# A change to a kernel

A Trainium2 kernel in raw Bass. Each change is traced through the code before it is run; then its result is given, and at the end why.

## The inputs

From the reference program:

~~~python
D_MODEL = 1024
BATCH = 1
SEQ = 512
DEPTH = 1
N_MIXERS = 2
N_META = 16
FOX_HEADS = 16
FOX_HEAD_DIM = D_MODEL // FOX_HEADS
FOX_Q_BLOCK = 128
HGRN_EXPAND = 128
HGRN_HEADS = D_MODEL // HGRN_EXPAND
HGRN_DK = HGRN_EXPAND
HGRN_DV = D_MODEL // HGRN_HEADS
HGRN_CHUNK = 64
FFN_HIDDEN = -(-8 * D_MODEL // (3 * 256)) * 256
N_FOX = (DEPTH + N_MIXERS - 1) // N_MIXERS
N_HGRN = DEPTH // N_MIXERS
EPS = 1e-6
CHUNK = 64
D_CONV = D_MODEL
CONV_K = 31
SSM_EXPAND = 2
D_INNER = SSM_EXPAND * D_MODEL
SSM_HEADDIM = 64
SSM_HEADS = D_INNER // SSM_HEADDIM
SSM_GROUPS = 4
SSM_HPG = SSM_HEADS // SSM_GROUPS
SSM_STATE = 128
SSM_CONV_K = 4
N_BRANCHES = 2
IN_GLU = 2 * D_CONV
IN_Z = D_INNER
IN_XBC = D_INNER + 2 * SSM_GROUPS * SSM_STATE
IN_DT = SSM_HEADS
IN_GATE = N_BRANCHES * D_MODEL
D_IN_PROJ = IN_GLU + IN_Z + IN_XBC + IN_DT + IN_GATE
MOE_GROUPS = 8
MOE_EXPERTS_PER_GROUP = 8
N_EXPERTS = MOE_GROUPS * MOE_EXPERTS_PER_GROUP
MOE_TOP_K = 2
D_FF_EXPERT = D_MODEL // 2
def setup_inputs(seed=0):
    out = dict(first_inputs(seed))
    for name, value in second_inputs(seed + 1).items():
        if name != "x":
            out[name + "_2"] = value
    return out
def setup_inputs(seed=0):
    import zlib
    import numpy as np
    out = dict(_drawn_inputs(seed))
    spreads = {}
    factors = {'attn_norm': 6.557,
     'ffn_norm': 3.544,
     'fox_q_norm': 8.0,
     'fox_k_norm': 8.0,
     'b_ada_2': 2.958,
     'norm1_g_2': 7.913,
     'cv_dw_b_2': 8.0,
     'cv_ln_g_2': 8.0,
     'cv_ln_b_2': 8.0,
     'ssm_conv_b_2': 8.0,
     'd_skip_2': 168.803,
     'ssm_norm_g_2': 8.0,
     'norm2_g_2': 6.317,
     'b_grp_2': 8.0,
     'b_er_2': 8.0,
     'final_g_2': 23.86}
    for name, (base, spread) in spreads.items():
        noise = np.random.default_rng([zlib.crc32(name.encode()), seed]).standard_normal(out[name].shape)
        drawn = base * np.exp(spread * noise) if base else spread * noise
        out[name] = jnp.asarray(drawn.astype(out[name].dtype))
    for name, factor in factors.items():
        out[name] = (out[name] * factor).astype(out[name].dtype)
    return out
~~~

## The kernel

This version passes the check below. Parts that the changes do not touch are left out, as marked.

~~~python
from collections import namedtuple
from contextlib import ExitStack
import numpy as np
import concourse.bass as bass
from concourse import mybir
F32 = mybir.dt.float32
U32 = mybir.dt.uint32
I32 = mybir.dt.int32
F32R = mybir.dt.float32r
ALU = mybir.AluOpType
ACT = mybir.ActivationFunctionType
AX = mybir.AxisListType.X
# ... lines 13 to 18 left out
NE = 64
# ... lines 20 to 24 left out
CONST_COLS = [("ident", 128), ("ones", 128), ("bones", 128), ("ustrict", 128), ("cmask", 128), ("smask", 128),
              ("iota8", 8), ("iota64", 64), ("tok", 4), ("eps", 1), ("sel4", 1), ("sel16", 16), ("half", 1), ("val", 8), ("one_eps", 2), ("eps2", 1), ("halves", 2)]
# ... lines 27 to 33 left out
        out[name] = (at, n)
        at += n
    return out, at
CO, CN = offsets(CONST_COLS)
PO, PN = offsets(PARAM_COLS)
NG = 6
HALVES = [(0, 12), (12, 10)]
SEGL = [(0, 512), (512, 16)]
SEGT = [(0, 512)]
DMA_SEMS = ["const", "in0", "in1", "in2", "in3", "param", "ol", "c_d", "nck0", "nck1", "w0", "w1", "xa0", "xa1", "xa2", "xb0", "xb1", "xb2",
            "spill", "sgs0", "sgs1", "yspill", "ysp0", "ysp1", "y01", "ymix", "sgb", "x2b", "rw", "n2d0", "n2d1", "scat",
            "xg0", "xg1", "yo0", "yo1", "g2", "g2b", "acs_d", "ab0", "ab1", "ab2", "out"]
SEMS = ["sq", "sq_used", "dg", "lo_p", "lo_d", "hn", "hnm", "hn_hi", "sc", "gr_hi", "gr_lo", "gr_used",
# ... lines 47 to 53 stand in the diff
SLOT_OF = (1, 0, 2)
Use = namedtuple("Use", "bank n full free ap")
Split = namedtuple("Split", "hi lo ready")
Gran = namedtuple("Gran", "load cols nk raw_at")
Load = namedtuple("Load", "parts slot value")
class Banks:
    def __init__(self, ps, full, free):
        self.ps, self.full, self.free = ps, full, free
        self.turn, self.count, self.uses = 0, [0] * 8, {}
    def take(self, *key, bank=None, skip=()):
        if bank is None:
            while self.turn % 8 in skip:
                self.turn += 1
# ... lines 67 to 75 left out
        self.engine, self.seen = engine, {}
    def wait_ge(self, sem, value):
        if self.seen.get(id(sem), 0) < value:
            self.seen[id(sem)] = value
            self.engine.wait_ge(sem, value)
class Count:
    def __init__(self, sem):
        self.sem, self.n = sem, 0
    def next(self):
        self.n += 1
        return self.sem
# ... lines 87 to 109 left out
    before, after = (sum(n for at, n in GATE_STEPS.items() if at < end) // 8 for end in (m, m + 1))
# ... lines 111 to 122 left out
def bank_table(ps):
# ... lines 124 to 146 left out
        for tt in range(4):
# ... lines 148 to 159 left out
    ps.before = list(ps.count)
# ... lines 161 to 169 left out
    ps.turn = 0
# ... lines 171 to 174 left out
    for half, (k0, nk) in enumerate(HALVES):
# ... lines 176 to 204 left out
    for tt in range(4):
# ... lines 206 to 270 left out
    for tt in range(4):
        t("lg", tt)
    held = {ps("lg", tt).bank for tt in range(4)}
    for nt in range(2, 8):
        t("mo", nt, skip=held)
        if nt in (5, 6):
            for tt in (0, 1) if nt == 5 else (2, 3):
                t("tok", tt, 0, skip=held)
    t("n2", skip=held)
    for tt in range(4):
        t("tok", tt, 1, skip=held)
    t("pos")
    t("list")
    t("rowl", bank=ps.turn % 8)
    t("ov")
    def gather(q):
        t("mx", q, 0)
        t("mx", q, 1)
# ... lines 289 to 298 stand in the diff
            t("mh", NE - 1)
        if n >= 2:
            t("my", n - 2)
    for tt in range(4):
        for half in range(2):
            t("sum", tt, half, bank=(4 + 2 * tt + half) % 8)
def weight_table(a, RG, RR, wf, wdt, sem):
    loads, grans, filled = [], [], [0, 0]
    def load(*parts):
        slot = len(loads) % 2
        ap = RG[:, slot * WC:(slot + 1) * WC]
        out = []
        for off, (nk, n), src in parts:
            out.append((ap[:, off:off + nk * n].rearrange("p (k n) -> p k n", k=nk), src))
        filled[slot] += 16 * (len(out) if loads else 2)
        loads.append(Load(out, sem[f"w{slot}"], filled[slot]))
# ... lines 315 to 321 left out
    def rows(w, c0):
        ap = load((0, (8, 512), wrows(w, 0, 8, c0, 512))).rearrange("p (k n) -> p k n", k=8)
        for j in range(4):
            grans.append((len(loads) - 1, ap[:, 2 * j:2 * j + 2, :]))
# ... lines 326 to 349 left out
    rows(fw, 2048)
    rows(fw, 2560)
# ... lines 352 to 372 left out
        for half in range(2):
# ... lines 374 to 418 left out
    for half, (k0, nk) in enumerate(HALVES):
# ... lines 420 to 446 left out
def build_program(nc, a):
    with ExitStack() as ctx:
        sem = {n: ctx.enter_context(nc.semaphore(n)) for n in DMA_SEMS + SEMS}
        osem = {n: ctx.enter_context(nc.semaphore("o_" + n)) for n in LOOP_SEMS}
        full = [ctx.enter_context(nc.semaphore(f"full{b}")) for b in range(8)]
        free = [ctx.enter_context(nc.semaphore(f"free{b}")) for b in range(8)]
        parts = {}
        for name, off, n in [(f"r{off}", off, n) for off, n in PARTS_AT] + [("ring_r", 32768 + 2 * WC, 2 * WC), *((f"expert{i}", 12288 + 3 * WC * i, 3 * WC) for i in range(3))]:
            with ExitStack() as under:
                if off:
                    under.enter_context(nc.sbuf_tensor("before_" + name, [128, off], F32))
                parts[name] = under.enter_context(nc.sbuf_tensor(name, [128, n], F32 if name.startswith("expert") else F32R))
        A = ctx.enter_context(nc.sbuf_tensor("arena", [128, 32768], F32))
# ... lines 460 to 462 left out
        SCR = ctx.enter_context(nc.sbuf_tensor("scr", [128, 1640], F32))
        CBM = ctx.enter_context(nc.sbuf_tensor("cbm", [128, 512], F32))
        ST = ctx.enter_context(nc.sbuf_tensor("stat", [128, 16], F32))
        PS = ctx.enter_context(nc.psum_tensor("ps", [128, 8, 512], F32))
        RR = parts["ring_r"]
        PSF = PS[:, :, :].rearrange("p a b -> p (a b)")
        ps = Banks(PS, full, free)
# ... lines 470 to 479 left out
        def view(off, *dims):
            v = A[:, off:off + int(np.prod(dims))]
            if len(dims) == 2:
                v = v.rearrange("p (a b) -> p a b", a=dims[0])
            return v
# ... lines 485 to 494 left out
        TMP = [SCR[:, 0:528], SCR[:, 528:1056]]
        RST = SCR[:, 1056:1584]
        ACC = RST
        MEAN = CBM[:, :]
        SC = SCR[:, 1584:1592]
        MOD = SCR[:, 1592:1640]
        ADAP = view(30080, 1, 512)[:, 0, :]
        hT = view(0, 8, L)
# ... lines 503 to 506 left out
        kT, v = view(8448, 8, L), view(13696, 4, D)
        vm = view(31184, 1, D)[:, 0, :]
        SEL8 = A[:, 32208:32336]
        qT = view(17792, 8, T)
        oH, oL = parts_at(8448, 8)[:, :, 0:T], parts_at(17792, 8)
        FL = view(23872, 4, L)[0:16]
        cT = FL[:, 0, :]
        NCK = [view(21888 + 1824 * i, 2, 912) for i in range(2)]
        PB = [(SCR, 0), (A, 1056), (A, 0)]
        PT = [view(12672, 2, 512), view(2112, 2, 512)]
        PF = [A[:, 25536 + 128 * i:25664 + 128 * i] for i in range(2)]
        PTM = A[:, 3136:3648]
        GB = [A[:, 3648:4160], A[:, 32240:32752], A[:, 30080:30592], SCR[:, 1056:1568]]
# ... lines 520 to 526 left out
        x2 = view(28672, 8, T)
        n1H, n1L = parts_at(0, 8), parts_at(4096, 8)
        UW = T + 30
        u_rows, cv = view(8192, 8, UW), view(12528, 8, T)
        cvH, cvL = parts_at(8192, 8), parts_at(12528, 8)
        ymix = view(28672, 8, T)
        Bf, Cf, Bt = view(18432, 4, T), view(20480, 4, T), view(22528, 4, 512)
        RAW = [A[:, at:at + 515] for at in (24576, 25092, 16640)] + [SCR[:, 0:515]]
        DT = view(25632, 4, T)[0:32]
        dtT, acsT = DT[:, 0, :], DT[:, 2, :]
        ALOG = P("alog", 0, 32)
        TK = view(27680, 5, 128)
        SGS = [A[:, 17408 + 512 * i:17920 + 512 * i] for i in range(2)]
        xsf, xdt, yT = view(8192, 4, T), view(10240, 4, 512), view(28672, 8, T)
# ... lines 541 to 544 left out
        MB = [view(12288, 2, 512), view(17408, 2, 512), view(26656, 2, 512)]
        CB2 = cols(CBM[:, :], 1).broadcast_to([128, 2, 512])
        ymix2, x2b, y01, SG = view(24576, 8, T), view(0, 8, T), view(8192, 8, T), view(20480, 8, T)
        yH, yL = [parts_at(12288, 8), parts_at(4096, 8)], [parts_at(8192, 8), parts_at(28672, 8)]
        mH, mL = parts_at(16384, 8), parts_at(24576, 8)
        RW = cols(SCR[:, 0:576], 8)
        RWG, RBC = view(9584, 8, 72), A[:, 10608:10680]
        SH2, SC2 = MOD[:, 24:32], SC
        LG = view(8768, 4, 72)
        gmax, gidx, emax, eidx, eg, el8 = (view(9088 + o, 4, 8) for o in (0, 32, 64, 96, 128, 200))
        s1, s2, gp, tmp1, tmp2 = (view(9248 + 4 * i, 4, 1) for i in (0, 1, 2, 5, 6))
        msel, OHS = view(9328, 4, 64), view(10096, 4, 64)
        msel_gx = msel.rearrange("p t (g x) -> p t g x", g=8)
        OH = [view(9584 + 256 * i, 4, 64) for i in range(2)]
        placed = cols(SCR[:, 1056:1312], 4)
        NB, INC, VV = (A[:, 10352 + 64 * i:10416 + 64 * i] for i in range(3))
        KEEP = CBM[:, 0:64]
        WK = [cols(KEEP[:, 4 * i:4 * i + 4], 4) for i in range(2)]
        SLOTU = CBM[:, 80:88].bitcast(U32)
        IDX, IDX2 = (cols(CBM[:, at:at + 32].bitcast(U32), 4) for at in (320, 352))
        TOKROW, YROW = CBM[:, 88:120].bitcast(U32), CBM[:, 256:320].bitcast(U32)
# ... lines 566 to 578 stand in the diff
        SL = [view(10752 + 256 * i, 4, 64) for i in range(2)]
        OXG, OXT = XG[0][0:BLK, :], view(2048, 8, BLK)
        G2, FG = SCR[:, 0:512], A[:, 11264:12288]
        GATE0 = cols(SCR[:, 512:1024], 4)
        SS = KEEP[:, 16:20]
        Y = [[A[:, 12288 + 2048 * tt + 1024 * i:12288 + 2048 * tt + 1024 * (i + 1)] for i in range(2)] for tt in range(4)]
        OUT = [A[:, 20480 + 1024 * tt:20480 + 1024 * (tt + 1)] for tt in range(4)]
        def nck(p):
            return NCK[p % 2]
        def head_row(m, hh):
            x, at = PB[m % 3]
            n = 128 * (m % 4 + 1)
            return x[:, at + 512 - n:at + 528] if hh == 0 else x[:, at + 528:at + 544 + n]
# ... lines 592 to 610 left out
        def per_head(row, c, g):
            at = c * 32 + 8 * g
            return TK[:, row, at:at + 8].rearrange("p (h d) -> p h d", d=1).broadcast_to([128, 8, 64])
        def pick(n, h, m):
            return C("ident", 0, n)[:, h:h + 1].broadcast_to([n, m])
# ... lines 616 to 653 left out
        def expert_load(n, *whats):
            slot = SLOT_OF[n % 3]
            lo, hi = AT[whats[0]], AT[whats[-1]] + WC
            name = f"xa{slot}" if whats == ("w2",) else f"xb{slot}"
# ... lines 658 to 660 left out
            expert_loads.append((n, whats, EX[slot][:, lo:hi], a["wx"][n][:, lo:hi], sem[name]))
        first = [("w3", 0), ("w2", 2)]
        for what, n in (first[::-1] if len(loads) % 2 else first) + [("w1", 0), ("w3", 1), ("w2", 1), ("w1", 1), ("w2", 0), ("w1", 2), ("w3", 2)]:
            expert_load(n, what)
        for n in range(3, NE + 2):
            if n < NE - 1:
                expert_load(n, "w1", "w3")
            if n == NE - 2:
                expert_load(NE - 1, "w1", "w3")
# ... lines 670 to 680 left out
        XM = Split(mH, mL, lambda k: (sem["m_lo"], k + 1))
# ... lines 682 to 689 left out
        def pe(e):
# ... lines 691 to 697 left out
            def tile(out, X, use, k0=0, first=True, last=True, between={}):
                t, wh, wl = granule()
                nk = wh.shape[1]
                if first:
                    w.wait_ge(use.free, use.n)
                for k in range(nk):
# ... lines 704 to 706 left out
                    e.matmul(out, wh[:, k, :], X.hi[:, k0 + k, :], start=first and k == 0, stop=False)
# ... lines 708 to 713 left out
            def pair(uses, X, k0=0, first=True, last=True):
                gs = [granule() for _ in uses]
                nk = gs[0][1].shape[1]
                if first:
                    for use in uses:
                        w.wait_ge(use.free, use.n)
                for k in range(nk):
                    w.wait_ge(*X.ready(k0 + k))
                    for use, (_, wh, wl) in zip(uses, gs):
                        e.matmul(use.ap, wh[:, k, :], X.hi[:, k0 + k, :], start=first and k == 0, stop=False)
# ... lines 724 to 730 left out
            def fill(n, *key):
                u = ps(*key)
                w.wait_ge(u.free, u.n)
                filler(u.ap[0:64, 0:256], n)
# ... lines 735 to 771 left out
            def meta(u, ld, raw):
                w.wait_ge(loads[ld].slot, loads[ld].value)
# ... lines 774 to 779 left out
            def head_norm(stage, j):
                i = norm_at(stage, j)[0]
                if i is not None:
                    if (stage, j) == ("k", 7):
                        fill(3, "nm", i, 0)
# ... lines 785 to 790 left out
            fill(11, "x")
# ... lines 792 to 942 left out
            for half, (k0, nk) in enumerate(HALVES):
# ... lines 944 to 949 left out
                for c in range(4):
                    for j in range(2):
                        u = ps("fo", half, 2 * c + j)
                        for r in (0, 8):
                            tile(u.ap, XH[half], u, k0=r, first=r == 0, last=r == 8)
# ... lines 955 to 967 left out
            fill(2, *conv_tiles(0)[0])
# ... lines 969 to 1014 left out
            fill(4, "ln")
# ... lines 1016 to 1028 left out
            e.matmul(u.ap[:, 0:128], ident[:, 127:128].broadcast_to([128, 128]), TK[:, 1, :], start=True, stop=True).then_inc(u.full, 1)
# ... lines 1030 to 1121 left out
            for c in range(2):
                for r in (1, 0):
                    for j in range(4 if (c, r) == (0, 1) else 0, 4):
                        u = ps("so", 4 * c + j)
                        tile(u.ap, XY[r], u, first=r == 1, last=r == 0)
            def logits(k):
                w.wait_ge(sem["rwg"], 1)
# ... lines 1129 to 1136 left out
            def by_token(tt, half):
                u = ps("tok", tt, half)
# ... lines 1139 to 1143 left out
            for nt in range(8):
                whole("mo", nt, X=XM)
                if nt == 0:
# ... lines 1147 to 1149 left out
                    for k in range(8):
                        m = e.matmul(u.ap[:, 0:72], modcol(3, k).broadcast_to([128, 128]), RW[:, k, :], start=k == 0, stop=k == 7)
# ... lines 1152 to 1162 left out
            fill(6, "pos")
            u = ps("pos")
            w.wait_ge(sem["ohs"], 1)
            w.wait_ge(u.free, u.n)
            e.matmul(u.ap[:, 0:256], C("ustrict"), OHS.rearrange("p a b -> p (a b)"), start=True, stop=False)
            for k in range(3):
                m = e.matmul(u.ap[:, 64 * (k + 1):256], ones, OHS[:, k:k + 1, :].broadcast_to([128, 3 - k, 64]), start=False, stop=k == 2)
            m.then_inc(u.full, 1)
            u = ps("list")
            w.wait_ge(u.free, u.n)
            for k in range(4):
                e.matmul(u.ap[:, NE:2 * NE], ones, OHS[:, k, :], start=k == 0, stop=k == 3)
            fill(2, "rowl")
            def seated(u, j):
                for i in range(2):
                    w.wait_ge(sem["seat"], i + 1)
                    for tt in range(4):
                        for hh in range(2):
                            m = e.matmul(u.ap[64 * hh:64 * hh + 64, 0:NE], SEAT[:, i, tt, :], ASN[i][:, j, tt, :], start=i == 0 and tt == 0, stop=i == 1 and tt == 3)
                m.then_inc(u.full, 1)
            w.wait_ge(sem["asn"], 4)
            seated(u, 0)
# ... lines 1185 to 1194 stand in the diff
                    for j in range(4):
                        k = 4 * half + j
                        m = e.transpose(u.ap[:, j * 128:(j + 1) * 128], XG[i][:, k * 128:(k + 1) * 128], ident)
                    m.then_inc(u.full, 1)
            def hidden(ex):
                q, s = divmod(ex, 2)
                w1, s1_, n1_ = matrix("w1", ex)
                w3, s3_, n3_ = matrix("w3", ex)
                u = ps("mh", ex)
                w.wait_ge(u.free, u.n)
                w.wait_ge(s1_, n1_)
                for k in range(8):
# ... lines 1207 to 1213 stand in the diff
                m.then_inc(u.full, 1)
            def turn(ex):
                u, uh = ps("mt", ex), ps("mh", ex)
                w.wait_ge(uh.free, uh.n + 1)
                w.wait_ge(u.free, u.n)
                for j in range(4):
                    m = e.transpose(u.ap[:, j * 128:(j + 1) * 128], H13[ex % 2][:, j * 128:(j + 1) * 128], ident)
                m.then_inc(u.full, 1)
            def result(ex):
                w2, s2_, n2_ = matrix("w2", ex)
                u, ut = ps("my", ex), ps("mt", ex)
                w.wait_ge(s2_, n2_)
                w.wait_ge(ut.free, ut.n + 1)
                w.wait_ge(u.free, u.n)
                for k in range(4):
                    if ex == NE - 1:
                        w.wait_ge(sem[LAST_PARTS[k - 1]], 32) if k else w.wait_ge(s2_, n2_)
# ... lines 1231 to 1244 stand in the diff
                    w.wait_ge(u.free, u.n)
                    e.matmul(u.ap[0:1, 0:OVER], KEEP[:, 24:25], ident[:, 0:OVER], start=True, stop=True).then_inc(u.full, 1)
                if 1 <= n <= NE:
                    turn(n - 1)
                if n == NE - 2:
                    hidden(NE - 1)
                if n >= 2:
                    result(n - 2)
            def block(at, done):
                loop_wait(e, osem["gather"], done * 16)
                for k in range(8):
                    m = e.transpose(PS[:, 0, k * BLK:(k + 1) * BLK], OXG[:, k * 128:(k + 1) * 128], C("ident", 0, BLK)[:, 0:BLK])
# ... lines 1257 to 1273 left out
            def kept(tt):
                for half in range(2):
                    u, uh = ps("sum", tt, half), ps("tok", tt, half)
                    w.wait_ge(uh.free, uh.n + 1)
                    w.wait_ge(u.free, u.n)
                    e.matmul(u.ap, ident, h2t[:, tt, 512 * half:512 * half + 512], start=True, stop=False)
            def gated(tt):
                w.wait_ge(sem["wk"], 3)
# ... lines 1282 to 1292 left out
        def over_count(e):
            e.wait_ge(ps("ov").free, ps("ov").n + 1)
            e.wait_ge(sem["ovl"], 2)
# ... lines 1296 to 1306 left out
        def act(e):
            w = Once(e)
            t_next = [0]
            def split_to(last):
                while t_next[0] <= min(last, len(grans) - 1):
# ... lines 1312 to 1316 left out
                    else:
                        w.wait_ge(loads[ld].slot, 16 if t < 2 else loads[ld].value)
# ... lines 1319 to 1333 left out
            def root(u, name, nk, early=True):
                if name != "x":
                    w.wait_ge(sem["dg"], diags[name] - 1)
                if early:
                    e.activation(ST[:, 12:13], C("eps"), ACT.Sqrt)
                return evict(ST[:, 0:4], u, ACT.Sqrt, src=u.ap[:, 0:4], scale=1.0 / nk, bias=C("eps"))
# ... lines 1340 to 1367 left out
            e.activation(ST[:, 12:13], C("eps"), ACT.Sqrt)
# ... lines 1369 to 1379 left out
            evict(ST[0:NM, 4:5], u, ACT.Sqrt, src=u.ap[0:NM, 0:1], scale=1.0 / D, bias=C("eps", 0, NM))
# ... lines 1381 to 1384 left out
            e.activation(cols(SEL8, 8), cols(C("sel16"), 1).broadcast_to([128, 8, NM]), ACT.Copy).then_inc(sem["sc"], 1)
# ... lines 1386 to 1480 left out
            def squares_fin(k):
                square_after(ps("fo", 1, k), "fin", k, hT[:, k, NM:L])
                if k == 7:
                    e.activation(ST[:, 12:13], C("eps"), ACT.Sqrt)
# ... lines 1485 to 1505 left out
            e.activation(ST[:, 4:8], ST[:, 4:8], ACT.Sqrt, scale=1.0 / D, bias=C("eps2")).then_inc(ps("fin7").free, 1)
# ... lines 1507 to 1515 left out
            evict(ST[:, 8:12], u, ACT.Sqrt, src=u.ap[:, 0:4], scale=1.0 / D, bias=C("eps"))
# ... lines 1517 to 1676 left out
            def high_y(i):
                w.wait_ge(sem["yl"], 8 + i + 1)
                e.activation(yH[1][:, i, :], yT[:, i, :], ACT.Copy).then_inc(sem["y_hi"], 1)
# ... lines 1680 to 1701 left out
            for k in range(8):
                e.activation(yH[0][:, k, :], y01[:, k, :], ACT.Copy).then_inc(sem["y_hi"], 1)
            for c in range(2):
                for _ in range(8 if c else 5):
                    next_tile()
                for j in range(4):
                    nt = 4 * c + j
                    w.wait_ge(sem["mx"], nt + 1)
                    e.activation(mH[:, nt, :], ymix2[:, nt, :], ACT.Copy).then_inc(sem["m_hi"], 1)
            def by_token(tt, half):
                evict(h2t[:, tt, 512 * half:512 * half + 512], ps("tok", tt, half), ACT.Copy)
# ... lines 1713 to 1719 left out
            e.activation(ST[:, 12:13], C("eps"), ACT.Sqrt)
# ... lines 1721 to 1723 left out
            def row(tt, *halves):
                w.wait_ge(sem["nr"], 1)
                at = slice(512 * halves[0], 512 * halves[-1] + 512)
                for half in halves:
                    u = ps("tok", tt, half)
                    w.wait_ge(u.free, u.n + 1)
                return e.activation(n2t[tt][:, at], h2t[:, tt, at], ACT.Identity, scale=ST[:, tt:tt + 1])
            def kept(tt):
                w.wait_ge(sem["nrow"], tt + 1)
# ... lines 1733 to 1735 left out
            for tt in (0, 1):
                by_token(tt, 1)
                row(tt, 1).then_inc(sem["nrow"], 1)
# ... lines 1739 to 1741 left out
            for tt in (2, 3):
                row(tt, 0, 1).then_inc(sem["nrow"], 1)
                kept(tt)
            w.wait_ge(sem["rt_d"], 1)
            e.activation(eg, eg, ACT.Exp).then_inc(sem["rt_a"], 1)
            w.wait_ge(sem["rt_d"], 2)
            e.activation(eg, eg, ACT.Exp).then_inc(sem["rt_a"], 1)
# ... lines 1749 to 1755 left out
            for n in range(NE + 1):
                if n == 2:
                    w.wait_ge(sem["g2"], 16)
                    for i in range(2):
                        w.wait_ge(sem[f"n2d{i}"], 32)
                        at = 2 * D + 512 * i
                        e.dma_start(G2[64 * i:64 * i + 64, :], a["g2_d"][:, at:at + 512].broadcast_to([64, 512])).then_inc(sem["g2b"], 16)
                    e.dma_start(FG, a["final_g"].broadcast_to([128, D])).then_inc(sem["param"], 16)
                if n < NE:
# ... lines 1765 to 1777 left out
            e.activation(SS, C("tok"), ACT.Sqrt).then_inc(sem["fc_a"], 1)
# ... lines 1779 to 1791 left out
        def dve(e):
            w = Once(e)
            d = Count(sem["dve_c"])
            def last():
                w.wait_ge(d.sem, d.n)
# ... lines 1797 to 1801 left out
            def diagonal(r):
                return e.tensor_tensor(cols(RST[:, :T], 4), cols(ident, 1).broadcast_to([128, 4, 128]),
                                       r.rearrange("p (a b) -> p a b", b=1).broadcast_to([128, 4, 128]), ALU.mult).then_inc(sem["dg"], 1)
# ... lines 1805 to 1844 left out
            def ada(n):
                i, aw = ada_load[n]
                w.wait_ge(sem["sc"], 1)
                w.wait_ge(loads[i].slot, loads[i].value)
# ... lines 1849 to 1895 left out
            e.reciprocal(ST[:, 0:4], ST[:, 0:4]).then_inc(d.next(), 1)
            w.wait_ge(ps("xq").free, ps("xq").n + 1)
            e.reciprocal(ST[0:NM, 4:5], ST[0:NM, 4:5]).then_inc(d.next(), 1)
            last()
            diagonal(ST[:, 0:4])
            e.tensor_scalar(RST[0:NM, T:L], C("ident", 0, NM)[:, 0:NM], ST[0:NM, 4:5], None, ALU.mult).then_inc(sem["dg"], 1)
# ... lines 1902 to 1938 left out
            def forget_part(j):
# ... lines 1940 to 1945 left out
                if j == 7:
# ... lines 1947 to 1949 left out
                    e.tensor_tensor_scan(cT, C("ones", 0, 16)[:, 0:1].broadcast_to([16, L]), FL[:, 1, :], 0.0, ALU.mult, ALU.subtract).then_inc(sem["cscan"], 1)
# ... lines 1951 to 1968 left out
            for m in range(32 + 3):
# ... lines 1970 to 1994 left out
                if 1 <= m < 33:
# ... lines 1996 to 2001 left out
                    e.tensor_tensor(cols(PF[i % 2][:, at], 2), cols(prefix(m - 1), 2),
                                    SUM[:, 2 * m - 2:2 * m].rearrange("p (a b) -> p a b", b=1).broadcast_to([128, 2, NM]), ALU.mult).then_inc(sem["pfx"], 1)
# ... lines 2004 to 2033 left out
            e.reciprocal(ST[:, 0:4], ST[:, 0:4]).then_inc(d.next(), 1)
            last()
            diagonal(ST[:, 0:4])
# ... lines 2037 to 2080 left out
            e.tensor_copy(ST[:, 4:8], u.ap[:, 0:4]).then_inc(d.next(), 1)
            last()
            w.wait_ge(u7.full, u7.n + 1)
            e.tensor_tensor(ST[:, 4:8], ST[:, 4:8], u7.ap[:, 0:4], ALU.add).then_inc(u.free, 1)
            r = factors(u7, ub, ST[:, 4:8])
# ... lines 2086 to 2101 left out
            e.reciprocal(ST[:, 8:12], ST[:, 8:12]).then_inc(d.next(), 1)
# ... lines 2103 to 2186 left out
            r = factors(ps("ln"), ub, ST[:, 0:4])
# ... lines 2188 to 2247 left out
            def low_y(i):
                src, hi, lo = (yT, yH[1], yL[1]) if i < 8 else (y01, yH[0], yL[0])
                low("y", i, lo[:, i % 8, :], src[:, i % 8, :], hi[:, i % 8, :], sem["y_hi"], i + 1)
            def group_norm(g):
# ... lines 2252 to 2256 left out
                r = factors(ps("gn", g), ub, ST[:, 0:4])
# ... lines 2258 to 2266 left out
            def rows(g, j):
                short_conv(8 + 4 * g + j, [xsf[:, j, :], xsf[:, j + 1, :]], [xsf[:, j, :], xsf[:, j + 1, :]])
# ... lines 2269 to 2280 left out
            for g in range(4):
                u = ps("cb", g)
                w.wait_ge(u.full, u.n + 1)
                sm = cols(C("smask"), 1).broadcast_to([128, 4, 128])
# ... lines 2285 to 2306 left out
                if g < 3:
                    rows(g + 1, 0)
# ... lines 2309 to 2311 left out
                if g < 3:
                    rows(g + 1, 2)
            group_norm(3)
            w.wait_ge(sem["yl"], 16)
            diagonal(ST[:, 8:12])
            for i in (9, 11, 13, 15):
                low_y(i)
            for nt in range(8):
# ... lines 2320 to 2328 left out
                e.tensor_tensor(ymix2[:, nt, :], ymix2[:, nt, :], SG[:, nt, :], ALU.add).then_inc(sem["mx"], 1)
                w.wait_ge(sem["x2b"], 16)
                w.wait_ge(ps("rx").full, ps("rx").n + 1)
                e.tensor_tensor(x2b[:, nt, :], x2b[:, nt, :], ps("rx").ap, ALU.mult).then_inc(sem["x2r"], 1)
            w.wait_ge(sem["x2r"], 8)
# ... lines 2334 to 2339 left out
            e.tensor_tensor(RWG, RW, SC.rearrange("p (a b) -> p a b", b=1).broadcast_to([128, 8, 72]), ALU.mult).then_inc(sem["rwg"], 1)
# ... lines 2341 to 2355 left out
            bc = lambda x, n: x.broadcast_to([128, 4, n])
            u = ps("n2")
            w.wait_ge(u.free, u.n + 1)
            e.reciprocal(ST[:, 0:4], ST[:, 0:4]).then_inc(sem["nr"], 1)
            w.wait_ge(sem["nr"], 1)
            w.wait_ge(ps("cr").free, ps("cr").n + 1)
            for tt in range(4):
                u = ps("lg", tt)
                w.wait_ge(u.full, u.n + 1)
                e.scalar_tensor_tensor(LG[:, tt, :], u.ap[:, 0:72], ST[:, tt:tt + 1], RBC, ALU.mult, ALU.add).then_inc(u.free, 1)
# ... lines 2366 to 2375 left out
            e.tensor_tensor(eg, LG[:, :, 0:8], bc(gmax[:, :, 0:1], 8), ALU.subtract).then_inc(sem["rt_d"], 1)
            last()
            e.tensor_tensor(el8, cols(C("iota8"), 1).broadcast_to([128, 4, 8]), bc(gidx[:, :, 0:1], 8), ALU.is_equal).then_inc(d.next(), 1)
            last()
            e.tensor_tensor(msel_gx, LG[:, :, 8:72].rearrange("p t (g x) -> p t g x", g=8),
                            el8.rearrange("p t (g o) -> p t g o", o=1).broadcast_to([128, 4, 8, 8]), ALU.mult).then_inc(d.next(), 1)
# ... lines 2382 to 2388 left out
                e.max_index(IDX2[:, tt, :], emax[:, tt, :], el8[:, tt, :]).then_inc(d.next(), 1)
            e.tensor_scalar(gidx[:, :, 0:1], gidx[:, :, 0:1], 8.0, None, ALU.mult).then_inc(d.next(), 1)
            two_back()
            e.tensor_copy(eidx, IDX2).then_inc(d.next(), 1)
            last()
            e.tensor_tensor(eidx[:, :, 0:2], eidx[:, :, 0:2], bc(gidx[:, :, 0:1], 2), ALU.add).then_inc(d.next(), 1)
            last()
            i64 = cols(C("iota64"), 1).broadcast_to([128, 4, 64])
            for i in range(2):
                e.tensor_tensor(OH[i], i64, bc(eidx[:, :, i:i + 1], 64), ALU.is_equal).then_inc(d.next(), 1)
            last()
            e.tensor_tensor(OHS, OH[0], OH[1], ALU.add).then_inc(sem["ohs"], 1)
            for j, vals in enumerate((C("tok"), C("val"))):
# ... lines 2402 to 2407 stand in the diff
                e.tensor_tensor(placed if i else msel, OH[i], cols(u.ap[:, 0:256], 4), ALU.mult).then_inc(d.next(), 1)
            two_back()
            e.tensor_reduce(tmp1, msel, AX, ALU.add).then_inc(d.next(), 1)
            two_back()
            e.sem_inc(ps("pos").free, 1)
            e.tensor_reduce(tmp2, placed, AX, ALU.add).then_inc(d.next(), 1)
            places = C("iota64").rearrange("p (o b a) -> p o a b", o=1, b=4).broadcast_to([128, 4, 16, 4])
            for i, seat in enumerate((tmp1, tmp2)):
# ... lines 2416 to 2421 stand in the diff
                half = u.ap[64 * s:64 * s + 64, 0:NE].rearrange("p (q s) -> p s q", s=2)[:, s, :]
                e.tensor_scalar(TOKROW[64 * s:64 * s + 64, :], half, AWAY, None, ALU.add).then_inc(sem["list"], 1)
            e.tensor_copy(CNT, u.ap[:, NE:2 * NE]).then_inc(sem["list"], 1)
            w.wait_ge(sem["list"], 3)
            e.sem_inc(u.free, 1)
            u = ps("rowl")
            w.wait_ge(u.full, u.n + 1)
            e.tensor_scalar(YROW, u.ap[:, 0:NE], C("half"), AWAY, ALU.add, ALU.add).then_inc(u.free, 1)
            w.wait_ge(sem["rt_a"], 1)
            e.tensor_reduce(s1, eg, AX, ALU.add).then_inc(d.next(), 1)
            last()
            e.reciprocal(gp, s1).then_inc(d.next(), 1)
            e.tensor_tensor(eg, emax, bc(emax[:, :, 0:1], 8), ALU.subtract).then_inc(sem["rt_d"], 1)
            def overflow_list():
# ... lines 2436 to 2445 left out
                e.tensor_scalar(NB, INC, C("tok")[:, 0:1], None, ALU.is_le).then_inc(d.next(), 1)
                last()
                e.tensor_reduce(KEEP[:, 24:25], NB, AX, ALU.add).then_inc(sem["ovl"], 1)
                vb = cols(VV, 1).broadcast_to([128, 4, 64])
                for i, seat in enumerate((tmp1, tmp2)):
                    e.tensor_tensor(msel, OH[i], vb, ALU.mult).then_inc(d.next(), 1)
# ... lines 2452 to 2454 left out
                    e.tensor_tensor(s1, s1, seat, ALU.add).then_inc(d.next(), 1)
                    e.tensor_scalar(s2, seat, float(BLK), NONE, ALU.is_lt, ALU.mult).then_inc(d.next(), 1)
# ... lines 2457 to 2459 left out
                    e.tensor_copy(SLOTU[:, 4 * i:4 * i + 4].rearrange("p (a b) -> p a b", b=1), s1).then_inc(sem["slot"], 1)
                    w.wait_ge(sem["slot"], i + 1)
                e.tensor_scalar(VALU[:, 0, 0:4], C("tok"), 0.0, None, ALU.add).then_inc(sem["slot"], 1)
                e.tensor_scalar(VALU[:, 0, 4:8], C("tok"), 0.0, None, ALU.add).then_inc(sem["slot"], 1)
                e.tensor_scalar(VALU[:, 1, :], C("val"), -1.0, None, ALU.add).then_inc(sem["slot"], 1)
                e.tensor_scalar(VALU[:, 2, :], C("val"), 1023.0, None, ALU.add).then_inc(sem["slot"], 1)
                u = ps("ov")
                w.wait_ge(u.full, u.n + 1)
                e.tensor_copy(OVI[:, 0:OVER], u.ap[0:1, 0:OVER]).then_inc(u.free, 1)
                e.tensor_copy(OVI[:, OVER:OVER + 1], INC[0:1, 63:64]).then_inc(sem["ovl"], 1)
            def by_row(x, n):
                return x.rearrange("p (a b) -> p a b", b=1).broadcast_to([128, x.shape[1], n])
            def rows(q):
                i = q % 2
                if q >= 2:
                    u = ps("mh", 2 * q - 3)
                    w.wait_ge(u.full, u.n + 1)
                for half in range(2):
                    u = ps("mx", q, half)
# ... lines 2479 to 2485 stand in the diff
            w.wait_ge(sem["rt_a"], 2)
            e.tensor_reduce(s1, eg, AX, ALU.add).then_inc(d.next(), 1)
            last()
            e.reciprocal(s1, s1).then_inc(d.next(), 1)
            last()
            e.tensor_tensor(eg, eg, bc(s1, 8), ALU.mult).then_inc(d.next(), 1)
            last()
            e.tensor_tensor(s2, eg[:, :, 0:1], eg[:, :, 1:2], ALU.add).then_inc(d.next(), 1)
            last()
            e.reciprocal(s2, s2).then_inc(d.next(), 1)
            last()
            e.tensor_tensor(s2, s2, gp, ALU.mult).then_inc(d.next(), 1)
            last()
            for i in range(2):
                e.tensor_tensor(WK[i], eg[:, :, i:i + 1], s2, ALU.mult).then_inc(sem["wk"], 1)
            w.wait_ge(sem["wk"], 2)
            e.tensor_tensor(GATE0, cols(ident, 1).broadcast_to([128, 4, 128]), WK[0].broadcast_to([128, 4, 128]), ALU.mult).then_inc(sem["wk"], 1)
# ... lines 2503 to 2513 left out
            for n in range(NE + 2):
                if n < NE and n % 2 == 0 and n + 2 < NE:
                    rows(n // 2 + 1)
                if 1 <= n <= NE:
# ... lines 2518 to 2520 left out
            def block(at, done):
                loop_wait(e, osem["xt"], done)
                e.tensor_tensor(OXT, cols(PS[:, 0, :], 8), by_row(SC2, BLK), ALU.mult).then_inc(osem["xtm"], 1)
                loop_wait(e, osem["xtm"], done)
                e.tensor_tensor(OXT, OXT, by_row(SH2, BLK), ALU.add).then_inc(osem["xtc"], 1)
# ... lines 2526 to 2530 left out
            def total(tt):
# ... lines 2532 to 2537 left out
                e.scalar_tensor_tensor(cols(y0, 2), cols(y1, 2), KEEP[:, 4 + tt:5 + tt], PS[:, b:b + 2, :], ALU.mult, ALU.add).then_inc(sem["fc_d"], 1)
# ... lines 2539 to 2549 left out
        def pool(e):
# ... lines 2551 to 2572 left out
            mask = cols(C("cmask"), 1).broadcast_to([128, 4, 128])
# ... lines 2574 to 2622 left out
            def low_y(*rows):
                for i in rows:
                    j, k = divmod(i, 8)
                    low(yL[1 - j][:, k, :], (yT, y01)[j][:, k, :], yH[1 - j][:, k, :], sem["y_hi"], i + 1, lows["y", i][0])
# ... lines 2627 to 2631 left out
            for c in range(2):
                tiles(8 if c else 5)
                for j in range(4):
                    nt = 4 * c + j
                    low(mL[:, nt, :], ymix2[:, nt, :], mH[:, nt, :], sem["m_hi"], nt + 1, sem["m_lo"])
            tiles(8)
            def rows(q):
                i = q % 2
                if q >= 2:
                    u = ps("mx", q - 2, 1)
                    w.wait_ge(u.full, u.n + 1)
                e.indirect_dma_start(XG[i], None, a["n2_d"], bass.IndirectOffsetOnAxis(ap=TOKROW[:, q:q + 1], axis=0),
                                     bounds_check=T - 1, oob_is_err=False).then_inc(sem[f"xg{i}"], 16)
            def results(ex):
                u = ps("my", ex)
                w.wait_ge(u.free, u.n + 1)
                w.wait_ge(ps("rowl").free, ps("rowl").n + 1)
                e.indirect_dma_start(a["y_d"], bass.IndirectOffsetOnAxis(ap=YROW[:, ex:ex + 1], axis=0), YO[ex % 2], None,
                                     bounds_check=4 * T - 1, oob_is_err=False).then_inc(sem[f"yo{ex % 2}"], 16)
            w.wait_ge(sem["list"], 2)
            w.wait_ge(sem["n2d0"], 32)
            w.wait_ge(sem["n2d1"], 32)
            for tt in range(4):
# ... lines 2655 to 2661 stand in the diff
                    rows(n // 2 + 2)
                if n == 3:
                    w.wait_ge(sem["ol"], 48)
                    w.wait_ge(sem["slot"], 6)
                if n >= 2:
                    results(n - 2)
                if 3 <= n < 27:
                    i, at = divmod(n - 3, 8)
                    e.indirect_dma_start(a[("tok_d", "row0_d", "row1_d")[i]], bass.IndirectOffsetOnAxis(ap=SLOTU[:, at:at + 1], axis=0), VALU[:, i, at:at + 1], None,
                                         bounds_check=OVER * BLK - 1, oob_is_err=False).then_inc(sem["scat"], 16)
            def block(at, done):
                loop_wait(e, osem["load"], done * 64)
                e.indirect_dma_start(OXG, None, a["n2_d"], bass.IndirectOffsetOnAxis(ap=LX, axis=0), bounds_check=T - 1, oob_is_err=False).then_inc(osem["gather"], 16)
# ... lines 2675 to 2677 left out
                e.sem_inc(osem["next"], 1)
            over_blocks(e, over_count(e), block)
        def sp(e):
            w = Once(e)
            pairs_after = dict(zip(ssd_load[1:] + [ssd_load[-1] + 1], ((0, 1, 2, 3), (4, 5), (6, 7), (8, 9), (10, 11), (12, 13), (14,), (15,))))
            def spread(p):
# ... lines 2684 to 2694 left out
                rows = a["acs_d"].rearrange("(o h) n -> o h n", o=1)
                e.dma_start(MB[p % 3], rows[:, 2 * p:2 * p + 2].broadcast_to([128, 2, T])).then_inc(done, 16)
                for hh in range(2):
                    e.dma_start(EB[p % 3][64 * hh:64 * hh + 64, :], a["acs_d"][2 * p + hh:2 * p + hh + 1].broadcast_to([64, T])).then_inc(done, 16)
            (dst, src), = loads[0].parts
            e.dma_start(dst[:, :, 0:256], src[:, :, 0:256]).then_inc(loads[0].slot, 16)
            for i in range(3):
                w.wait_ge(sem[f"in{i}"], 16)
            w.wait_ge(loads[0].slot, 16)
            e.dma_start(dst[:, :, 256:512], src[:, :, 256:512]).then_inc(loads[0].slot, 16)
            def nck_rows(p):
                for at, c0, n in ((0, 0, 400), (400, NM, T)):
                    src = a["c_d"].rearrange("(o h) n -> o h n", o=1)[:, 2 * p:2 * p + 2, c0:c0 + n].broadcast_to([128, 2, n])
                    e.dma_start(nck(p)[:, :, at:at + n], src).then_inc(sem[f"nck{p % 2}"], 16)
            for i, ld in enumerate(loads):
# ... lines 2710 to 2716 left out
                if any(i == at for at, _ in ada_load.values()):
                    w.wait_ge(loads[i - 1].slot, loads[i - 1].value)
                for dst, src in ld.parts if i else ():
                    e.dma_start(dst, src).then_inc(ld.slot, 16)
# ... lines 2721 to 2730 left out
                        if j >= 2:
                            w.wait_ge(sem["o_lo"], 5 + j)
                        e.dma_start(hT[:, 2 * j:2 * j + 2, :], a["xT"][:, 2 * j:2 * j + 2, :]).then_inc(sem[f"in{j}"], 16)
                for p in pairs_after.get(i, ()):
                    spread(p)
            for i, (ex, whats, dst, src, done) in enumerate(expert_loads):
                if i < 2:
                    for rs, value in released(len(loads) - 2 + i):
                        w.wait_ge(rs, value)
                elif i < 9:
                    u = ps("so" if i < 5 else "mo", 7)
                    w.wait_ge(u.full, u.n + 1)
# ... lines 2743 to 2749 stand in the diff
                if (whats, ex) == (("w1", "w3"), NE - 1):
                    for half in range(2):
                        at = slice(2048 * half, 2048 * half + 2048)
                        e.dma_start(cols(dst, 2)[:, :, at], cols(src, 2)[:, :, at]).then_inc(sem["sgb"] if half else done, 16)
                elif (whats, ex) == (("w2",), NE - 1):
                    for k in range(4):
                        e.dma_start(cols(dst, 4)[:, k, :], cols(src, 4)[:, k, :]).then_inc(sem[LAST_PARTS[k - 1]] if k else done, 16)
                else:
                    e.dma_start(dst, src).then_inc(done, 16)
            def block(at, done):
                loop_wait(e, osem["next"], done)
                ex = e.value_load(OVI[0:1, bass.ds(at, 1)], min_val=0, max_val=NE - 1)
# ... lines 2762 to 2766 left out
            for ex in (NE - 2, NE - 1):
                u = ps("my", ex)
                w.wait_ge(u.free, u.n + 1)
                w.wait_ge(sem[f"yo{ex % 2}"], 16 * NE // 2)
            e.sem_inc(osem["next"], 1)
            over_blocks(e, n, block)
            e.wait_ge(osem["next"], n + 1)
# ... lines 2774 to 2786 left out
def shape_constants():
# ... lines 2788 to 2800 left out
    put("tok", i[:, None] + 128 * np.arange(4)[None])
# ... lines 2802 to 2810 left out
def lay_params(x):
    p = np.zeros((128, PN), np.float32)
    def put(name, v, rows=128):
        at, n = PO[name]
        p[:rows, at:at + n] = v
# ... lines 2816 to 2836 left out
    put("rb", np.broadcast_to(np.concatenate([x["b_grp_2"][0], x["b_er_2"][0]])[None], (128, 72)))
# ... lines 2838 to 2840 left out
def arrays(x):
    xt = np.concatenate([x["meta_tokens"], x["x"][0]], axis=0)
    return {
# ... lines 2844 to 2849 left out
        "w_mix_out": x["w_mix_out_2"][0], "wx": np.concatenate([np.asarray(x[name][0]).reshape(NE, k, 128, WC // k).transpose(0, 2, 1, 3).reshape(NE, 128, WC) for name, k in (("w2_2", 4), ("w1_2", 8), ("w3_2", 8))], axis=2),
# ... lines 2851 to 2868 left out
~~~

## The check

Each version is built for the chip and then run in the instruction-level simulator with its race detector on. The run must end, and the outputs must be finite and agree with the reference within bounds. A version can fail by a data race, a semaphore race, a deadlock, NaN or inf, wrong values, a read of memory that it has not written, or a refusal by the build. The simulator fills memory that was never written with NaN and refuses most reads of bytes that still belong to an earlier tile.

## Change 1, to the kernel above

~~~diff
--- before.py
+++ after.py
@@ -47,7 +47,7 @@
         "nsq", "nrm", "pfx", "lp_d", "lp_a", "cscan", "nckm", "qk", "sdone", "pmax", "pexp", "prec", "pnorm", "pv", "o_hi", "o_lo",
         "adv", "gs", "hx", "hid_hi", "hid_lo", "x2", "n1", "n1_hi", "uzero", "cv", "xbc", "bc", "alog", "acs",
         "tk_d", "tk2", "cvc", "cvn", "cv_s", "cv_hi", "xs", "cb", "mrel", "mexp", "mm", "xd", "yg", "yl",
-        "y_hi", "mx", "x2r", "m_hi", "m_lo", "rwg", "nr", "nrow", "rt_d", "rt_a", "wk", "ohs", "ovl", "slot", "list", "asn", "seat",
+        "y_hi", "mx", "x2r", "m_hi", "m_lo", "rwg", "nr", "nrow", "rt_d", "rt_a", "wk", "ohs", "ovl", "first", "slot", "list", "asn", "seat",
         "xt", "sl", "ht", "fc_a", "fc_d", "res", "dve_c"]
 LOOP_SEMS = ["load", "gather", "xt", "xtm", "xtc", "h", "hc", "ht", "silu", "mul", "y", "yc", "store", "next", "end", "pad"]
 LAST_PARTS = ["ymix", "x2b", "y01"]
@@ -289,10 +289,12 @@
     gather(0)
     for n in range(NE + 2):
         if n < NE:
-            if n % 2 == 0 and n + 2 < NE:
+            if n % 2 == 0 and 0 < n < NE - 2:
                 gather(n // 2 + 1)
             if n < NE - 1:
                 t("mh", n)
+            if n == 1:
+                gather(1)
         if 1 <= n <= NE:
             t("mt", n - 1)
         if n == NE - 2:
@@ -566,13 +568,15 @@
         OVI = CBM[0:1, 124:141].bitcast(I32)
         LX, LY = CBM[0:BLK, 142:143].bitcast(U32), CBM[:, 143:144].bitcast(U32)
         VALU = cols(CBM[:, 144:168].bitcast(U32), 3)
+        CHOSEN = [KEEP[:, 28 + 8 * i:36 + 8 * i].rearrange("p (t s o) -> p t s o", t=4, s=2) for i in range(2)]
+        FIRST = [SCR[:, 512 * i:512 * i + 512].rearrange("p (t s x) -> p t s x", t=4, s=2) for i in range(2)]
         SEAT = A[:, 10752:11264].rearrange("p (i t j) -> p i t j", i=2, t=4)
         ASN = [A[:, 11264 + 512 * i:11776 + 512 * i].rearrange("p (w t x) -> p w t x", w=2, t=4) for i in range(2)]
         CNT = CBM[:, 188:252]
         h2t = view(4096, 4, D)
         n2t = [A[:, 1024 * tt:1024 * tt + 1024] for tt in range(4)]
         XG = [A[:, 1024 * i:1024 * (i + 1)] for i in range(2)]
-        XT = [view(2048 + 1024 * i, 8, 128) for i in range(2)]
+        XT = [view(11264, 8, 128)] + [view(2048 + 1024 * (q % 2), 8, 128) for q in range(1, NE // 2)]
         H13 = [A[:, 8192 + 512 * i:8192 + 512 * (i + 1)] for i in range(2)]
         YO = [A[:, 9216 + 512 * i:9216 + 512 * (i + 1)] for i in range(2)]
         HT = [view(10240 + 256 * i, 4, 64) for i in range(2)]
@@ -1185,10 +1189,22 @@
             u = ps("rowl")
             w.wait_ge(u.free, u.n)
             seated(u, 1)
-            fill(6, "mx", 0, 0)
+            fill(1, "mx", 0, 0)
+            def first_rows_of_pair():
+                w.wait_ge(sem["first"], 1)
+                for half in range(2):
+                    u = ps("mx", 0, half)
+                    w.wait_ge(u.free, u.n)
+                    for j in range(4):
+                        k = 4 * half + j
+                        for tt in range(4):
+                            w.wait_ge(ps("tok", tt, half).free, ps("tok", tt, half).n + 1)
+                            m = e.matmul(u.ap[:, j * 128:(j + 1) * 128], h2t[:, tt, 128 * k:128 * k + 128],
+                                         FIRST[0][:, tt].rearrange("p s x -> p (s x)"), start=tt == 0, stop=tt == 3)
+                    m.then_inc(u.full, 1)
             def rows(q):
                 i = q % 2
-                w.wait_ge(sem[f"xg{i}"], 16 * (q // 2 + 1))
+                w.wait_ge(sem[f"xg{i}"], 16 * ((q + 1) // 2))
                 for half in range(2):
                     u = ps("mx", q, half)
                     w.wait_ge(u.free, u.n)
@@ -1207,7 +1223,7 @@
                     if ex == NE - 1 and k == 4:
                         w.wait_ge(sem["sgb"], 32)
                     w.wait_ge(ps("mx", q, k // 4).free, ps("mx", q, k // 4).n + 1)
-                    x = XT[q % 2][:, k, 64 * s:64 * s + 64]
+                    x = XT[q][:, k, 64 * s:64 * s + 64]
                     e.matmul(u.ap[0:64], x, cols(w1, 8)[:, k, :], start=k == 0, stop=k == 7)
                     w.wait_ge(s3_, n3_)
                     m = e.matmul(u.ap[64:128], x, cols(w3, 8)[:, k, :], start=k == 0, stop=k == 7)
@@ -1231,14 +1247,16 @@
                     for hh in range(2):
                         m = e.matmul(u.ap[64 * hh:64 * hh + 64], HT[ex % 2][:, k, :], cols(w2, 4)[:, k, 512 * hh:512 * hh + 512], start=k == 0, stop=k == 3)
                 m.then_inc(u.full, 1)
-            rows(0)
+            first_rows_of_pair()
             for n in range(NE + 2):
                 if n == 0:
                     hidden(0)
-                if n % 2 == 0 and n + 2 < NE:
+                if n % 2 == 0 and 0 < n < NE - 2:
                     rows(n // 2 + 1)
                 if 0 < n < NE - 1:
                     hidden(n)
+                if n == 1:
+                    rows(1)
                 if n == 0:
                     u = ps("ov")
                     w.wait_ge(sem["ovl"], 1)
@@ -2402,6 +2420,9 @@
                 for i in range(2):
                     val = vals[:, 4 * i * j:4 * i * j + 4].rearrange("p (a b) -> p a b", b=1)
                     e.scalar_tensor_tensor(ASN[i][:, j], bc(val, 64), -AWAY, OH[i], ALU.add, ALU.mult).then_inc(sem["asn"], 1)
+            for i in range(2):
+                e.tensor_tensor(CHOSEN[i], OH[i][:, :, 0:2].rearrange("p t (s o) -> p t s o", o=1),
+                                ST[:, 0:4].rearrange("p (t s o) -> p t s o", s=1, o=1).broadcast_to([128, 4, 2, 1]), ALU.mult).then_inc(d.next(), 1)
             u = ps("pos")
             w.wait_ge(u.full, u.n + 1)
             for i in range(2):
@@ -2416,6 +2437,12 @@
                 two_back() if i == 0 else last()
                 e.tensor_tensor(SEAT[:, i].rearrange("p t (a b) -> p t a b", b=4), places,
                                 seat.rearrange("p t (a b) -> p t a b", b=1).broadcast_to([128, 4, 16, 4]), ALU.is_equal).then_inc(sem["seat"], 1)
+            for i in range(2):
+                w.wait_ge(sem["seat"], i + 1)
+                e.tensor_tensor(FIRST[i], SEAT[:, i].rearrange("p t (o x) -> p t o x", o=1).broadcast_to([128, 4, 2, 64]),
+                                CHOSEN[i].broadcast_to([128, 4, 2, 64]), ALU.mult).then_inc(d.next(), 1)
+            last()
+            e.tensor_tensor(FIRST[0], FIRST[0], FIRST[1], ALU.add).then_inc(sem["first"], 1)
             u = ps("list")
             w.wait_ge(u.full, u.n + 1)
             for s in range(2):
@@ -2479,7 +2506,7 @@
                     w.wait_ge(u.full, u.n + 1)
                     for j in range(4):
                         k = 4 * half + j
-                        m = e.tensor_scalar(XT[i][:, k, :], u.ap[:, 128 * j:128 * j + 128], SC2[:, k:k + 1], SH2[:, k:k + 1], ALU.mult, ALU.add)
+                        m = e.tensor_scalar(XT[q][:, k, :], u.ap[:, 128 * j:128 * j + 128], SC2[:, k:k + 1], SH2[:, k:k + 1], ALU.mult, ALU.add)
                     m.then_inc(u.free, 1)
             rows(0)
             overflow_list()
@@ -2655,7 +2682,6 @@
                 for half in range(2):
                     u = ps("tok", tt, half)
                     w.wait_ge(u.full, u.n + 1)
-            rows(0)
             rows(1)
             for n in range(NE + 2):
                 if n % 2 == 0 and n + 4 < NE:
@@ -2743,7 +2769,7 @@
                     if i == 3:
                         w.wait_ge(sem["m_hi"], 8)
                     if i == 7:
-                        w.wait_ge(sem["xg0"], 16)
+                        w.wait_ge(sem["list"], 2)
                 else:
                     u = ps("my" if "w2" in whats else "mh", ex - 3)
                     w.wait_ge(u.full, u.n + 1)
~~~

### Trace

1. The hunks in diff order.
 - `SEMS` gains `"first"`.
 - Bank table: `gather(1)` moves from n=0 to after `t("mh", 1)`; even n now run from 2 to NE-4.
 - New views: `CHOSEN` on KEEP columns 28..43 and `FIRST` on SCR 0..1023. `XT[0]` moves to A 11264..12287; the list has 32 entries.
 - PE: `fill(6…)` becomes `fill(1…)`; `first_rows_of_pair` builds mx 0; the `xg` wait becomes `16 * ((q + 1) // 2)`; `XT[q]`; `rows(1)` moves after `hidden(1)`.
 - DVE: two `CHOSEN` products, two `FIRST` products and one add that increments `first`; `XT[q]` in `rows`.
 - Pool: `rows(0)` is removed.
 - SP: load i==7 waits on `list` 2 instead of `xg0` 16.

2. Semaphores and table indices. `first` is added once, incremented once by the DVE add, and waited on at 1 by PE. The printed lists plus 32 bank semaphores stay under the 256 on the core, of which some are reserved. `range(1, NE // 2)` gives 31 entries after the first, so q = 0..31 is covered. For q ≥ 1 the address is 2048 + 1024·(q%2), as before: q=1 at 3072, q=2 at 2048, q=31 at 3072.

3. Do PE uses follow bank-table order? Table: mx00, mx01, mh0, mh1, mx10, mx11, mt0, mx20, mx21, mh2, mt1, my0. PE: `first_rows_of_pair`, `hidden(0)`, ov, `hidden(1)`, `rows(1)`, `turn(0)`, then `rows(2)`, `hidden(2)`, `turn(1)`, `result(0)`. `ov` apart, which the table takes before mx00, the orders agree. At n=60 both use q=31; at n=62 neither gathers, and mh 63 follows mt 61 in both. The number of takes is unchanged, so later bank positions keep their rotation.

4. Can the new order deadlock? DVE runs `rows(0)`, then `overflow_list()`, which waits for ov full. PE issues ov after `hidden(0)`, which needs only mx 0 free and weights. DVE then reaches `rows(1)`; PE fills mx 1 after `hidden(1)`, which needs `XT[0]`, weights and its bank. Counting eight takes on from ov puts mx20 on or near ov's bank, and DVE frees ov before its own `rows(1)`. DVE's `rows(2)` waits for mh 1, issued earlier on PE. No cycle appears in the printed lines.

5. Gather counts. Pool issues q=1 (xg1 to 16), q=2 (xg0 to 16), q=3 (xg1 to 32), q=4 (xg0 to 32). PE waits `(q+1)//2`: q=1 gives 16, q=2 gives 16, q=3 gives 32, q=4 gives 32, and q=31 gives 256 on xg1, whose sixteenth gather is q=31. Two gathers on one semaphore are not in flight together, since q waits for mx(q-2,1) full, which PE gives after waiting for gather q-2. Rows(2) waits for mx(0,1), which the new function fills through `m.then_inc(u.full, 1)`.

6. Is XG[0] still initialised where a gather skips a row? XG[0] is A 0..1023, the same bytes as `n2t[0]`, written by ACT `row(0, …)`. The pool waits for `n2d0` and `n2d1` at 32 before any gather, so the bytes are finite and the stores of them have landed. Skipped rows are padding seats, as before.

7. `CHOSEN`: who orders its operands? `OH` was covered by `last()` before `OHS`. `ST[:, 0:4]` holds the reciprocal, and DVE waited on `nr` 1. Shapes: OH slice [128,4,2,1], ST broadcast from [128,4,1,1], KEEP slice of 8 as [128,4,2,1]. Columns 28..43 miss WK (0..7), SS (16..19), column 24 and SLOTU (80..). The omitted overflow lines could use KEEP further; no printed line does.
 Its read by `FIRST` is a DVE read after a DVE write, and the Trainium skill's VectorE page says the drain does not make that safe. Four `d` increments later `two_back()` waits for a count beyond both CHOSEN writes, so it is covered.

8. `FIRST`: DVE waits `seat` i+1 before reading each `SEAT[:, i]`, then `last()` covers both products before the add. Each operand has three free dims, the rank that the existing SEAT instruction uses, all fp32 in SBUF. SCR 0..1023 overlaps RW (0..575). PE reads RW for "cr", and DVE waited `ps("cr").free`; DVE's own RWG read is older. TMP also lies there. The n2 sum was waited on through `ps("n2").free`; later TMP readers and the filler's operands are in lines left out, and are not guessed at.

9. What later overwrites SCR? GATE0 (512..1023) is written by DVE after its own reads of FIRST[1], which PE never reads. G2 (0..511) is loaded by ACT at n=2. PE's last FIRST[0] read precedes mx 0 full, hence mh 0. ACT's earlier iterations handle mh 0 and mh 1 as far as the loop shape shows; the exact lines are left out.

10. New `XT[0]` against ASN, A 11264..12287. PE reads ASN in `seated(u, 0)` and `seated(u, 1)`, both before the mx 0 matmuls. DVE writes XT[0] only after `w.wait_ge(u.full, u.n + 1)` on mx 0. The TensorE page says matmuls complete in program order, so those reads are done.
 The same bytes are FG. ACT issues that DMA at n=2; hidden(1), the last reader of XT[0], must be finished. `turn(1)` needs mh 1 evicted, and ACT's n=1 pass under `if n < NE` is the natural evictor, but lines 1765 to 1777 are left out. This is the narrowest placement.

11. SEAT shares A 10752..11263 with SL. SL depends on mt 0, which follows PE's wait for `first`, so DVE's FIRST reads of SEAT are finished. H13[1] (8704..9215) covers emax; DVE's last printed emax read precedes `rows(0)`, and so mh 1. Moving `hidden(1)` ahead of `rows(1)` takes the xg1 wait and the mx 1 bank waits from ahead of it; the order after the emax read does not rest on them.

12. Are the values right? The matmul gives out[m, 64s+x] = Σ over tokens of h2t[token, 128k+m]·FIRST[token, s, x]. The old path transposed XG, whose row 64s+x is the token whose SEAT column x is set, scaled by ST in `n2t`. FIRST uses the same SEAT columns, so the permuted seat order matches TOKROW and YROW. `OH[i][:, :, 0:2]` picks experts 0 and 1, and CHOSEN carries ST. Adding i=0 and i=1 covers both choices. A seat above 63 matches nothing, as before. SC2 and SH2 are still applied by DVE. Empty seats become zero plus shift, finite.

13. The matmul itself: fp32 stationary [128,128], moving [128,128], output [128,128] in one bank. Each j starts with `start=tt == 0`, which clears the bank's bits but not data; the earlier j group is already complete, so nothing is lost. The one filler in that bank is overwritten. h2t is guarded by `ps("tok", tt, half).free` n+1 for every tt and the matching half, the same guard as `kept`.

14. SP i==7. The ninth-entry order makes i=7 expert 2's w1, slot 2, at floats 40960..45055, the first half of RR. Its readers are the weight tiles, and i ≥ 5 already waits for mo 7 full. Did `xg0` also protect something? It implied n2 stores and `list`, neither on these bytes. The replacement `list` 2 is reached by DVE in order, and the pool waits on the same value. No cycle: DVE's list increments do not need expert 2.

15. Weighing. No fault follows from the printed lines. The riskiest new access is XT[0] at A 11264, lying over both ASN and FG. The ASN side is closed by DVE's wait on mx 0 full; the FG side rests on ACT's mh 1 eviction before n=2, partly unseen. Next comes FIRST in SCR, closed by `ps("cr").free` and the n2 wait. The forecast is a pass.

Verdict before the run: it passes the check (chance of passing: 82 in 100).

### Result

The version passed the check. It also gave the right result on a Trainium2 chip.

## Why change 1 passed

A near version failed with a data race:

~~~text
RaceCondition: Single-core race (core 0)
WRITE(arena) without proper synchronization with prior op READ(arena) that updates n2d0 to 32, but this WRITE only waited on n2d0 >= 0. The prior op is SDMA packets on HWDGE queue of Activation (qActDynamicHW) engines 0,1,2,3,4,5,6,7,8,9,10,11,12,13,14,15 (#27 on engine 0).
Prior Instruction I-12106 : ACT DMACopy wait:S[nrow]>=3 out=[dt.float32@n2_d_set+262144:[[1024, 128], [1, 1024]]] in=[dt.float32@arena_set+2048:[[32768, 128], [1, 1024]]] queue=qActDynamicHW mode=Copy oob_is_err=True cce_op=AluOpType.bypass single_packet=False ant_dge_precooked=True  update:S[n2d0]+=16
[cut]
~~~

From that version to this one:

~~~diff
--- before.py
+++ after.py
@@ -577,5 +577,5 @@
         n2t = [A[:, 1024 * tt:1024 * tt + 1024] for tt in range(4)]
         XG = [A[:, 1024 * i:1024 * (i + 1)] for i in range(2)]
-        XT = [view(2048 + 1024 * i, 8, 128) for i in range(2)]
+        XT = [view(11264, 8, 128)] + [view(2048 + 1024 * (q % 2), 8, 128) for q in range(1, NE // 2)]
         H13 = [A[:, 8192 + 512 * i:8192 + 512 * (i + 1)] for i in range(2)]
         YO = [A[:, 9216 + 512 * i:9216 + 512 * (i + 1)] for i in range(2)]
@@ -1224,5 +1224,5 @@
                         w.wait_ge(sem["sgb"], 32)
                     w.wait_ge(ps("mx", q, k // 4).free, ps("mx", q, k // 4).n + 1)
-                    x = XT[q % 2][:, k, 64 * s:64 * s + 64]
+                    x = XT[q][:, k, 64 * s:64 * s + 64]
                     e.matmul(u.ap[0:64], x, cols(w1, 8)[:, k, :], start=k == 0, stop=k == 7)
                     w.wait_ge(s3_, n3_)
@@ -2507,5 +2507,5 @@
                     for j in range(4):
                         k = 4 * half + j
-                        m = e.tensor_scalar(XT[i][:, k, :], u.ap[:, 128 * j:128 * j + 128], SC2[:, k:k + 1], SH2[:, k:k + 1], ALU.mult, ALU.add)
+                        m = e.tensor_scalar(XT[q][:, k, :], u.ap[:, 128 * j:128 * j + 128], SC2[:, k:k + 1], SH2[:, k:k + 1], ALU.mult, ALU.add)
                     m.then_inc(u.free, 1)
             rows(0)
~~~

The place most likely to break is the first write of `XT[0]`. The change removes Pool's `rows(0)`, and with it a chain of waits: Pool waited for `n2d0` and `n2d1` at 32, PE waited for `xg0`, and DVE waited for mx 0 full. In the kernel before the change that chain ordered DVE's write of `XT[0]` at arena 2048 behind the stores out of `n2t`.

The new mx 0 comes from `h2t` and `FIRST[0]`, so its full count says nothing about those stores. The near version kept `XT[0]` at 2048..3071, the bytes of `n2t[2]`. Its message names the ACT DMA that reads `arena_set+2048` into `n2_d_set+262144` (256 rows of 1024), updates `n2d0` to 32, and meets a WRITE that waited on `n2d0 >= 0`. The writing instruction is cut; it is likely DVE's `tensor_scalar` in `rows(0)`.

Here `view(11264, 8, 128)` puts that write at 11264..12287, outside `n2t` (0..4095). Its older readers there, the `ASN` matmuls, precede mx 0 on PE, and DVE waits for mx 0 full. `XT[1]` (over `n2t[3]`) and `XT[2]` (over `n2t[2]`) still follow gathers that come after both `n2d` waits. The rule is the checker's, in the message: an engine's write over bytes that such an ACT DMA reads needs a wait that proves the DMA complete; the DMA page likewise makes the full completion count the ordering.

The trace in hindsight. The forecast was right. Step 10 came nearest: it picked the `XT[0]` move and closed its `ASN` side by DVE's wait on mx 0 full. It never asked why the view moved; step 6 saw `n2t[0]` under `XG[0]` and the `n2d` waits, but no step set `n2t[2]` against the old `XT[0]`.

Step 2 is false: "32 bank semaphores"; `full` and `free` have 8 each, so 16.

Steps 7, 8, 9 and 10 leaned on left-out lines: other uses of KEEP, later `TMP` readers, and ACT's evictions before the `FG` load at n=2. The pass settles these for the checker, and the right result on the chip agrees.

To carry over. When a gather or load is removed because its data now comes another way, list the DMA waits that its chain carried, and check every buffer first written behind that chain against the DMAs that still read those bytes.
